# A change to a kernel

A Trainium2 kernel in raw Bass. Each change is traced through the code before it is run; then its result is given, and at the end why.

## The inputs

From the reference program:

~~~python
D_MODEL = 1024
BATCH = 1
SEQ = 256
DEPTH = 2
N_EVEN = (DEPTH + 1) // 2
N_ODD = DEPTH // 2
MEM_LEN = 256
NORM_EPS = 1e-6
MLA_HEADS = 8
MLA_NOPE = 64
MLA_ROPE = 32
MLA_QK = MLA_NOPE + MLA_ROPE
MLA_V = 64
MLA_Q_RANK = 384
MLA_KV_RANK = 256
ROPE_BASE = 10000.0
Q_BLOCK = 128
RW_HEADS = 8
RW_HEAD = 64
RW_DIM = RW_HEADS * RW_HEAD
RW_DECAY_LORA = 64
RW_AAA_LORA = 64
RW_GATE_LORA = 128
RW_LN_EPS = 64e-5
MLA_IN = MLA_Q_RANK + MLA_KV_RANK + MLA_ROPE
RW_IN = 3 * RW_DIM + RW_DECAY_LORA + RW_AAA_LORA + RW_GATE_LORA
EVEN_IN = MLA_IN + RW_IN
EVEN_MIX = MLA_HEADS * MLA_V + RW_DIM
SSM_INNER = 2 * D_MODEL
SSM_HEAD = 64
SSM_HEADS = SSM_INNER // SSM_HEAD
SSM_GROUPS = 4
SSM_STATE = 128
SSM_CONV = 4
SSM_CHUNK = 256
SSM_CONV_DIM = SSM_INNER + 2 * SSM_GROUPS * SSM_STATE
ODD_IN = SSM_INNER + SSM_CONV_DIM + SSM_HEADS
X_HEADS = 4
X_HEAD = 128
X_DIM = X_HEADS * X_HEAD
FFN_HIDDEN = -((-8 * D_MODEL) // (3 * 256)) * 256
EPS = 1e-6
CONV_WIDTH = 4
LRU_BLOCKS = 8
def setup_inputs(seed=0):
    out = dict(first_inputs(seed))
    for name, value in second_inputs(seed + 1).items():
        if name != "x":
            out[name + "_2"] = value
    return out
def setup_inputs(seed=0):
    import zlib
    import numpy as np
    out = dict(_drawn_inputs(seed))
    spreads = {}
    factors = {'mla_q_norm': 3.19,
     'mla_q_hnorm': 3.383,
     'mla_k_hnorm': 4.449,
     'xa_norm_x': 3.919,
     'xa_norm_mem': 2.769,
     'xa_q_hnorm': 3.499,
     'xa_k_hnorm': 3.944,
     'ln_mix_2': 2.69,
     'ln_ffn_2': 2.677,
     'e_lru_b_a_2': 8.0,
     'e_lru_b_i_2': 4.09,
     'e_q_norm_2': 8.0,
     'e_k_norm_2': 8.0,
     'e_sinks_2': 24.368,
     'o_out_norm_2': 21.594}
    for name, (base, spread) in spreads.items():
        noise = np.random.default_rng([zlib.crc32(name.encode()), seed]).standard_normal(out[name].shape)
        drawn = base * np.exp(spread * noise) if base else spread * noise
        out[name] = jnp.asarray(drawn.astype(out[name].dtype))
    for name, factor in factors.items():
        out[name] = (out[name] * factor).astype(out[name].dtype)
    return out
~~~

## The kernel

This version passes the check below. Parts that the changes do not touch are left out, as marked.

~~~python
from contextlib import ExitStack
import numpy as np
import concourse.bass as bass
from concourse import mybir
F32 = mybir.dt.float32
F32R = mybir.dt.float32r
I32 = mybir.dt.int32
U32 = mybir.dt.uint32
ALU = mybir.AluOpType
ACT = mybir.ActivationFunctionType
AX = mybir.AxisListType.X
P = 128
T = 256
TT = T // P
D = 1024
KD = D // P
# ... lines 17 to 56 left out
    at, where = 0, {}
# ... lines 58 to 75 left out
    at, where = 0, {}
# ... lines 77 to 89 left out
def laid_out_experts(inputs):
# ... lines 91 to 94 left out
    w = np.asarray(inputs["o_moe_w_down_2"][0]).reshape(8, 7, 2, 2, P, D)
# ... lines 96 to 105 left out
    def at(self):
        return self.sem, self.count
# ... lines 108 to 113 left out
def build(nc, a, out, stages=None):
    with ExitStack() as ctx:
        def new_semaphore(name):
# ... lines 117 to 120 left out
        h_sb = sb("h", TT * D)
# ... lines 122 to 137 left out
        ARENA = (27040 - SMALL - D // 2 - 8) // 8 * 8
        squares = sb("squares_of_h", D // 2)
        h_sums = sb("sums_of_h", 8)[:, 0:2 * TT].rearrange("p (t n) -> p t n", t=TT)
        arena_base = nc.sbuf_base
        arena = sb("arena", ARENA)
# ... lines 143 to 148 left out
        x_parts = (x_high, x_low)
        PIECES, PIECE = 6, 1024
        piece_ring = nc.alloc_sbuf_tensor_at("pieces_high", [P, PIECES * PIECE], F32R,
                                             offset=arena_base + 4 * (ARENA - KD * T - PIECES * PIECE))
        piece_turn, piece_free = [0], [None] * PIECES
# ... lines 154 to 172 left out
        def room(cols, dt=F32):
            ap = arena[:, top[0]:top[0] + cols]
            top[0] += cols
            assert top[0] <= ARENA, top[0]
            return ap if dt == F32 else ap.bitcast(dt)
# ... lines 178 to 188 left out
        def room3(n, m):
            return room(n * m).rearrange("p (n m) -> p n m", m=m)
        V, S, M, G = (Lane(new_semaphore, n) for n in ("vector", "scalar", "tensor", "gpsimd"))
        block = ctx.enter_context(nc.Block())
        waited = {}
        def unseen(eng, *marks):
            for m in marks:
                if isinstance(m, list):
                    yield from unseen(eng, *m)
                elif m is not None and m[1] > waited.get((eng.engine, m[0].name), 0):
                    waited[eng.engine, m[0].name] = m[1]
                    yield m
        def enter(stage, keep=0, tensor_too=True):
            before = [lane.at() for lane in (V, S, M, G) if lane.count]
            for lane in (V, S, M, G):
# ... lines 204 to 220 left out
            top[0] = keep
# ... lines 222 to 244 left out
        def pass_over_first_slot(loads):
            turn, used = slot_turn[0], 0
            while used < loads:
# ... lines 248 to 252 left out
                if s is slots[0]:
# ... lines 254 to 266 left out
        def transpose_tiles(src, n_k, ready, dst, gain=None, gain_ready=None):
            marks = []
            for k0 in range(0, n_k, 2):
# ... lines 270 to 281 left out
                if gain is None:
# ... lines 283 to 298 left out
            return V.at() if gain is not None else S.at()
        def transpose_split(src, n_k, ready, high, low, gain, gain_ready, between=None):
            for k0 in range(0, n_k, 2):
                ks = range(k0, min(k0 + 2, n_k))
                if between is not None and k0 == n_k // 2:
                    between()
                bank = take_bank()
                @block.tensor
                def _(pe):
                    for due in unseen(pe, bank.free, ready(k0) if callable(ready) else ready):
                        pe.wait_ge(*due)
                    for k in ks:
                        for t in range(TT):
                            at = (k - k0) * T + t * P
                            last = pe.transpose(bank.ap[:, at:at + P], src[:, t, k * P:(k + 1) * P], ident)
                    last.then_inc(*M.tick())
                turned = M.at()
                part = lambda k: bank.ap[:, (k - k0) * T:(k - k0 + 1) * T]
                @block.scalar
                def _(act):
                    for due in unseen(act, gain_ready):
                        act.wait_ge(*due)
                    act.wait_ge(*turned)
                    for k in ks:
                        if gain is None:
                            act.copy(high[:, k, :], part(k)).then_inc(*S.tick())
                        else:
                            act.activation(high[:, k, :], part(k), ACT.Identity, scale=gain[:, k:k + 1]).then_inc(*S.tick())
                rounded = S.at()
                @block.vector
                def _(dve):
                    for due in unseen(dve, gain_ready):
                        dve.wait_ge(*due)
                    dve.wait_ge(*rounded)
                    for k in ks:
                        rest = high[:, k, :].bitcast(F32)
                        if gain is None:
                            dve.tensor_tensor(low[:, k, :], part(k), rest, ALU.subtract).then_inc(*V.tick())
                        else:
                            dve.scalar_tensor_tensor(out=low[:, k, :], in0=part(k), scalar=gain[:, k:k + 1], in1=rest,
                                                     op0=ALU.mult, op1=ALU.subtract).then_inc(*V.tick())
                bank.free = V.at()
            return V.at()
        def reciprocal_root(x, n, ready):
            @block.gpsimd
            def _(pool):
                for due in unseen(pool, ready):
                    pool.wait_ge(*due)
                pool.tensor_tensor(x, x, const("minus_half")[:, 0:n], ALU.pow).then_inc(*G.tick())
            return G.at()
        def row_rstd(src, n, ready, eps=EPS):
# ... lines 350 to 366 left out
        def sum_squares(t, half):
            added = V.at()
            @block.scalar
            def _(act):
# ... lines 371 to 373 left out
                act.activation(squares[:], h[:, t, half * 512:(half + 1) * 512], ACT.Square, scale=D ** -0.5,
# ... lines 375 to 385 left out
        def scaled_h(scaled):
            rstd, have = rstd_of_h()
            marks = []
            @block.vector
            def _(dve):
                dve.wait_ge(*have)
                for half in range(2):
# ... lines 393 to 395 left out
                    marks.append(V.at())
            return lambda k0: marks[k0 // 4]
        def norm_rows(src, n, ready, eps=EPS):
# ... lines 399 to 407 left out
        def norm_turned(src, n, ready, dst, gain, gain_ready, early=None, between=None):
            if early is None:
# ... lines 410 to 417 left out
        def project(lhs, n_k, w, n_cols, ready, take, first_col=0, rows=P, loaded=None):
            chunk = 512 if n_k <= 8 else 256
            for c0 in range(0, n_cols, chunk):
                n = min(chunk, n_cols - c0)
                if loaded is None:
                    slot, view, _, landed = load_weights(w[:, first_col + c0:first_col + c0 + n], (rows, n_k, n))
                else:
                    slot, view, _, landed = loaded
                    view = view[:, :, c0:c0 + n]
                for t in range(TT):
# ... lines 428 to 437 left out
                    bank.free = take(bank.ap[:, 0:n], M.at(), t, c0, n)
        on_pool = [True]
        def split_piece(view, low_view, shape, landed, after=None):
            at = piece_turn[0] % PIECES
# ... lines 442 to 445 left out
            def _(act):
                for due in unseen(act, landed, piece_free[at], after):
# ... lines 448 to 450 left out
            def take_rest():
                if at % 2 or not on_pool[0]:
# ... lines 453 to 458 left out
                def _(pool):
                    pool.wait_ge(*rounded)
                    pool.tensor_tensor(low_view, view, high.bitcast(F32), ALU.subtract).then_inc(*G.tick())
                return G.at()
            return high, at, take_rest
        def run_ahead(i, count, split_one, split, parts_ready):
            if 0 <= i + PIECES - 1 < count and i + PIECES - 1 not in split:
                split_one(i + PIECES - 1)
            if 0 <= i + PIECES - 2 < count and i + PIECES - 2 not in parts_ready:
                parts_ready[i + PIECES - 2] = split[i + PIECES - 2][2]()
        def project_parts(lhs, n_k, w, n_cols, ready, take, first_col=0, after=None, during={}):
            rows = P
            chunk = 512 if n_k <= 8 else 256
            pieces, split, parts_ready = [], {}, {}
            for c0 in range(0, n_cols, chunk):
                n = min(chunk, n_cols - c0)
                each = max(1, PIECE // n)
                pieces += [(c0, n, k0, min(k0 + each, n_k)) for k0 in range(0, n_k, each)]
            slot_of_chunk = {}
            def split_one(i):
                c0, n, k0, k1 = pieces[i]
                if k0 == 0:
                    slot_of_chunk[c0] = load_weights(w[:, first_col + c0:first_col + c0 + n], (rows, n_k, n))
                _, view, low, landed = slot_of_chunk[c0]
                split[i] = split_piece(view[:, k0:k1, :], low[:, k0:k1, :], (rows, k1 - k0, n), landed, after)
# ... lines 484 to 491 stand in the diff
                run_ahead(i, len(pieces), split_one, split, parts_ready)
                if k0 == 0:
                    two = [take_bank() for _ in range(TT)]
                slot, _, low, _ = slot_of_chunk[c0]
                high, at, _ = split[i]
                @block.tensor
                def _(pe):
                    for due in unseen(pe, [b.free for b in two], ready, parts_ready[i]):
                        pe.wait_ge(*due)
                    for k in range(k0, k1):
                        for t in range(TT):
                            tok = slice(t * P, (t + 1) * P)
                            last = passes(pe, two[t].ap[:, 0:n], tuple(x[0:rows, k, tok] for x in lhs),
                                          (high[:, k - k0, :], low[:, k, :]), start=(k == 0), stop=(k == n_k - 1))
                    last.then_inc(*M.tick())
                piece_free[at] = slot.free = M.at()
                if k1 == n_k:
                    for t in range(TT):
                        two[t].free = take(two[t].ap[:, 0:n], slot.free, t, c0, n)
                if i in during:
                    during[i]()
# ... lines 513 to 516 left out
        def project_few(parts, n, ready, dst, turned_sb=None):
            slot, low, high, at, parts_ready = parts
            turned_sb = room(T) if turned_sb is None else turned_sb
            bank, bank2 = take_bank(), take_bank()
            @block.tensor
            def _(pe):
                for due in unseen(pe, bank.free, ready, parts_ready):
# ... lines 524 to 551 left out
        def copy_out(dst):
            def take(ps, mark, t, c0, n):
# ... lines 554 to 565 left out
            return take
# ... lines 567 to 573 left out
        def both():
            return [V.at(), S.at()]
# ... lines 576 to 614 left out
        def attention(q, k, v, heads, d, dv, scale, y, ready, mask=None, causal=False, sink=None):
# ... lines 616 to 639 left out
            def scores(i):
# ... lines 641 to 654 left out
                def _(dve):
                    for due in unseen(dve, have, weights.get(i - 2), sum_used.get(i - 4)):
                        dve.wait_ge(*due)
                    if mask is not None:
# ... lines 659 to 665 left out
                    if sink is not None:
# ... lines 667 to 672 left out
                def _(act):
# ... lines 674 to 678 left out
                    if sink is not None:
                        act.activation(sm["es"], sm["nm"], ACT.Exp, bias=sink[:, i:i + 1]).then_inc(*S.tick())
                weights[i] = S.at()
            def turn_weights(i):
# ... lines 683 to 685 left out
                def _(dve):
                    for due in unseen(dve, weights[i]):
                        dve.wait_ge(*due)
                    if sink is not None:
# ... lines 690 to 742 left out
        def paired_attention(qkv, H, KVH, N, scale, y, ready, mask, sink, during):
# ... lines 744 to 753 left out
            def _(pool):
                for due in unseen(pool, ready):
                    pool.wait_ge(*due)
                for t in range(TT):
                    pool.tensor_copy(twice[:, t].rearrange("p j (s n) -> p j s n", s=2),
                                     qkv[:, t, H * N:HK * N].rearrange("p (j n) -> p j n", n=N).unsqueeze(2).to_broadcast([P, KVH, 2, N])
                                     ).then_inc(*G.tick())
            doubled = G.at()
# ... lines 762 to 891 left out
            for n in range(pairs + 3):
# ... lines 893 to 900 left out
                if n < len(during):
                    during[n]()
            return V.at()
        def invert(groups, during={}):
# ... lines 905 to 918 left out
            for n, s in enumerate(LEVELS):
                for g in groups:
                    @block.gpsimd
                    def _(pool):
                        for due in unseen(pool, g["ready"], g.get("level_used")):
                            pool.wait_ge(*due)
                        pool.tensor_tensor(r4(g["NL"]), g["NT"], wide(const(f"level{s}")), ALU.mult).then_inc(*G.tick())
                    level = G.at()
# ... lines 927 to 944 left out
                    g["y_have"] = S.at()
                final = n == len(LEVELS) - 1
                for g in groups:
                    bz, bzt = take_bank(), take_bank()
                    @block.tensor
                    def _(pe):
                        for due in unseen(pe, bz.free, bzt.free, g["y_have"]):
# ... lines 952 to 970 left out
                if n in during:
                    during[n]()
        def mla_and_rwkv():
            QR, KVR, RO, NO, HD = 384, 256, 32, 64, 96
            H = 8
            RW = 512
            MI = QR + KVR + RO
            IN = MI + 3 * RW + 256
# ... lines 979 to 982 left out
            proj = room3(TT, IN)
            y = room3(TT, D)
            keep = top[0]
            def x_turned(first_piece):
                normed = norm_turned(h, D, dict(enumerate(x_landed)), x_parts, g_in, columns_landed, between=first_piece)
# ... lines 988 to 995 left out
            project_parts(x_parts, KD, a["ev_w_in"][0], IN, x_turned, copy_out(proj))
            have = both()
# ... lines 998 to 1012 left out
            mem_ready = memory_once()
            top[0] = keep
# ... lines 1015 to 1058 left out
            write_shift = rwkv_shift(proj[:, :, MI:IN], have)
            loaded, mu = rwkv_load(have, uq[0])
            top[0] = before_norms
            s1, s1_ready = norm_rows(proj[:, :, 0:QR], QR, have)
            s2, s2_ready = norm_rows(proj[:, :, QR:QR + KVR], KVR, have)
            n1 = transpose_tiles(s1, 3, s1_ready, cqT, g_q, params_landed)
            n2 = transpose_tiles(s2, 2, s2_ready, ckvT, g_kv, params_landed)
            shifted = write_shift(loaded[0], mu)
            project(cqT, 3, a["mla_w_uq"][0], H * HD, n1, copy_out(q), loaded=uq)
            q_have = both()
            uq[0].free = [uq[0].free, shifted]
# ... lines 1070 to 1072 left out
            project(ckvT, 2, a["mla_w_ukv"][0], H * 128, n2, copy_out(kv), loaded=ukv)
            kv_have = both()
            for half in range(2):
                product = memory_product(0, half, mem_ready[0], shifted)
# ... lines 1077 to 1082 left out
            def _(pool):
                for due in unseen(pool, kv_have):
                    pool.wait_ge(*due)
                for t in range(TT):
                    pool.tensor_copy(kh[t][:, :, 0:NO], kvh[t][:, :, 0:NO]).then_inc(*G.tick())
                    pool.tensor_copy(kh[t][:, :, NO:HD], proj[:, t, QR + KVR:MI].unsqueeze(1).to_broadcast([P, H, RO])
                                     ).then_inc(*G.tick())
            k_have = G.at()
# ... lines 1091 to 1093 left out
                for t in range(TT):
                    cos, sin = (x[:, t, :].unsqueeze(1).to_broadcast([P, H, 16]) for x in tables)
                    rotated = rotate(xh[t][:, :, NO:NO + 16], xh[t][:, :, NO + 16:HD], cos, sin, None,
                                     [done_q, done_k, rope_ready, V.at()], hs)
            top[0] = before_norms
# ... lines 1099 to 1114 stand in the diff
        def rwkv_load(have, shared):
            RW = 512
            par = Params("rwkv", by_sync=True)
            @block.sync
            def _(sp):
                for due in unseen(sp, have):
                    sp.wait_ge(*due)
            mu = par.load(shared.ap[:, SLOT - 3 * RW - 256:SLOT], a["rw_mu"][0].partition_broadcast(P))
            top[0] = ARENA - 3 * RW - 6 * RW
            w2a2 = room(RW)
            for j, n in enumerate(("rw_w2", "rw_a2")):
                par.load(w2a2[64 * j:64 * j + 64, :], a[n][0])
            g2 = par.load(room(RW), a["rw_g2"][0])
            names = ("rw_w0", "rw_a0", "rw_k_k", "rw_k_a", "rw_ln_g", "rw_ln_b")
            dead_rows = arena[:, top[0]:top[0] + 4 * RW]
            rows = {n: par.rows(a[n][0], RW) for n in names}
            r_k = par.rows(a["rw_r_k"][0].rearrange("h n -> (h n)"), RW)
            return (par, rows, r_k, w2a2, g2, dead_rows), mu
        def rwkv_shift(p, have):
            slot = take_slot()
            assert slot is memory_slot
# ... lines 1136 to 1154 left out
            def write(par, mu):
                @block.vector
                def _(dve):
                    for due in unseen(dve, (shift_sem, 64)):
                        dve.wait_ge(*due)
                    dve.wait_ge(*par.landed())
                    dve.wait_ge(*zeroed)
                    dve.tensor_tensor(prev, prev, p, ALU.subtract).then_inc(*V.tick())
                    dve.wait_ge(*V.at())
                    dve.tensor_tensor(prev, prev, mu.unsqueeze(1).to_broadcast([P, TT, wide]), ALU.mult).then_inc(*V.tick())
                    dve.wait_ge(*V.at())
# ... lines 1166 to 1176 stand in the diff
            lora = p[:, :, 3 * RW:]
            @block.scalar
            def _(act):
                for due in unseen(act, shifted):
                    act.wait_ge(*due)
                act.activation(lora[:, :, 0:64], lora[:, :, 0:64], ACT.Tanh).then_inc(*S.tick())
# ... lines 1183 to 1185 left out
            for j in range(2):
# ... lines 1187 to 1197 left out
                def _(dve):
                    for due in unseen(dve, shifted):
# ... lines 1200 to 1234 left out
            product = memory_half(0)
# ... lines 1236 to 1243 left out
            scratch = room3(TT, RW)
            by_head = lambda x: x.rearrange("p t (h n) -> p (t h) n", n=N)
            both_tiles = lambda x: x.unsqueeze(1).to_broadcast([P, TT, RW])
# ... lines 1247 to 1263 left out
            def _(dve):
                dve.tensor_scalar(scratch, lr, 1.0, None, ALU.subtract).then_inc(*V.tick())
                dve.wait_ge(*V.at())
                dve.tensor_tensor(scratch, scratch, both_tiles(rows["rw_k_a"]), ALU.mult).then_inc(*V.tick())
                dve.wait_ge(*V.at())
# ... lines 1269 to 1275 stand in the diff
                pool.wait_ge(*keys_have)
                pool.tensor_tensor(rk, r, k, ALU.mult).then_inc(*G.tick())
            unscaled_read = G.at()
            @block.gpsimd
            def _(pool):
                pool.wait_ge(*unscaled_read)
                pool.tensor_tensor(rk, rk, both_tiles(r_k), ALU.mult).then_inc(*G.tick())
            rk_have = G.at()
# ... lines 1284 to 1289 left out
            up, down = room3(TT, RW), room3(TT, RW)
# ... lines 1291 to 1365 left out
            idle = [None, None]
# ... lines 1367 to 1369 left out
            for t in range(TT):
                groups = [dict(work[g], mv=work[g]["TTm"].rearrange("p (h n) -> p h n", h=4)) for g in range(2)]
                copied = []
                def turn_pair(i):
# ... lines 1374 to 1384 left out
                    def _(act):
                        for due in unseen(act, turned, idle[0], idle[1], scaled):
# ... lines 1387 to 1390 left out
                def pair_scores(i):
# ... lines 1392 to 1403 left out
                    for g in range(2):
                        @block.vector
                        def _(dve):
                            for due in unseen(dve, have, idle[g]):
# ... lines 1408 to 1429 left out
                def sum_bonus():
                    @block.vector
                    def _(dve):
                        for due in unseen(dve, rk_have):
                            dve.wait_ge(*due)
                        dve.tensor_reduce(bonus, by_head(rk), AX, ALU.add).then_inc(*V.tick())
# ... lines 1436 to 1474 left out
                for g, w in enumerate(groups):
# ... lines 1476 to 1497 left out
                    idle[g] = M.at()
# ... lines 1499 to 1507 left out
                            dve.tensor_tensor(state[half[g], :].rearrange("p (h n) -> p h n", h=4),
                                              bank2.ap[half[g], 0:256].rearrange("p (h n) -> p h n", h=4),
                                              carry[half[g], :].unsqueeze(2).to_broadcast([N, 4, N]),
                                              ALU.mult).then_inc(*V.tick())
                        bank2.free = V.at()
# ... lines 1513 to 1518 stand in the diff
            yh = [y[:, t, :].rearrange("p (h n) -> p h n", n=N) for t in range(TT)]
            vh = [v[:, t, :].rearrange("p (h n) -> p h n", n=N) for t in range(TT)]
            sv = stats.rearrange("p (t h) -> p t h", t=TT)
            bv = bonus.rearrange("p (t h) -> p t h", t=TT)
            spare = kk
# ... lines 1524 to 1526 left out
            def _(dve):
                for due in unseen(dve, out_ready, idle[0], idle[1]):
# ... lines 1529 to 1535 left out
                    dve.tensor_tensor(yh[t], yh[t], wide(sv[:, t, :]), ALU.subtract).then_inc(*V.tick())
                dve.wait_ge(*V.at())
                dve.tensor_tensor(spare, y, y, ALU.mult).then_inc(*V.tick())
                dve.wait_ge(*V.at())
                for t in range(TT):
                    dve.tensor_reduce(sv[:, t, :], sh[t], AX, ALU.add).then_inc(*V.tick())
# ... lines 1542 to 1547 stand in the diff
                for t in range(TT):
                    dve.tensor_tensor(yh[t], yh[t], wide(sv[:, t, :]), ALU.mult).then_inc(*V.tick())
                    dve.tensor_tensor(sh[t], vh[t], wide(bv[:, t, :]), ALU.mult).then_inc(*V.tick())
                dve.wait_ge(*V.at())
                dve.tensor_tensor(y, y, both_tiles(rows["rw_ln_g"]), ALU.mult).then_inc(*V.tick())
                dve.tensor_tensor(spare, spare, both_tiles(rows["rw_ln_b"]), ALU.add).then_inc(*V.tick())
# ... lines 1554 to 1558 left out
        def project_turned(w, first_col, n_tiles, ready, take):
            behind = []
            for c0 in range(0, n_tiles, 4):
                slot, view, _, landed = load_weights(w[:, first_col + c0 * P:first_col + (c0 + 4) * P], (P, KD, 4 * P))
                for j in range(4):
# ... lines 1564 to 1573 left out
                    bank.free = take(c0 + j, bank.ap[:, 0:T], M.at())
# ... lines 1575 to 1580 left out
        def turned_parts(w, first_col, n_tiles):
            split, parts_ready, loaded = {}, {}, {}
            def split_one(i):
                c0, j = i // 4 * 4, i % 4
                if j == 0:
                    loaded[c0] = load_weights(w[:, first_col + c0 * P:first_col + (c0 + 4) * P], (P, KD, 4 * P))
                _, view, low, landed = loaded[c0]
                cols = slice(j * P, (j + 1) * P)
                split[i] = split_piece(view[:, :, cols], low[:, :, cols], (P, KD, P), landed)
            def early():
                for i in range(2):
                    split_one(i)
                for i in range(2):
                    parts_ready[i] = split[i][2]()
            def product(w, first_col, n_tiles, ready, take):
                behind = []
                for i in range(1 - PIECES, 0):
                    run_ahead(i, n_tiles, split_one, split, parts_ready)
                for i in range(n_tiles):
                    run_ahead(i, n_tiles, split_one, split, parts_ready)
                    slot, _, low, _ = loaded[i // 4 * 4]
                    high, at, _ = split[i]
# ... lines 1603 to 1605 left out
                    def _(pe):
                        for due in unseen(pe, bank.free, ready, parts_ready[i]):
# ... lines 1608 to 1613 left out
                    bank.free = take(i, bank.ap[:, 0:T], M.at())
# ... lines 1615 to 1621 left out
        def conv_project(w, first_col, n_tiles, taps, bias, params_ready, ready, func, finish, turned_by=project_turned):
# ... lines 1623 to 1625 left out
            def take(i, ps, mark):
                b = i % 4
                @block.vector
                def _(dve):
                    for due in unseen(dve, mark, params_ready, raw_free[b]):
                        dve.wait_ge(*due)
                    if bias is not None:
# ... lines 1633 to 1642 left out
                def squash(dst, after):
                    @block.scalar
                    def _(act):
                        for due in unseen(act, after):
# ... lines 1647 to 1655 left out
            turned_by(w, first_col, n_tiles, ready, take)
# ... lines 1657 to 1709 left out
        def mamba():
# ... lines 1711 to 1722 left out
            top[0] = keep = -(-top[0] // 8) * 8
# ... lines 1724 to 1749 left out
            split, parts_ready, loaded = {}, {}, {}
            def split_one(n):
                kind, i = items[n]
                at = (kind, i // 4)
                j = i % 4
                if at not in loaded:
                    if kind == "tile":
                        loaded[at] = load_weights(w_in[:, i * P:(i + 4) * P], (P, KD, 4 * P))
                    else:
                        loaded[at] = load_weights(w_out[i * P:(i + 4) * P, :], (P, 4, D))
                _, view, low_view, landed = loaded[at]
                if kind == "tile":
                    cols = slice(j * P, (j + 1) * P)
                    split[n] = split_piece(view[:, :, cols], low_view[:, :, cols], (P, KD, P), landed)
                else:
                    split[n] = split_piece(view[:, j:j + 1, :], low_view[:, j:j + 1, :], (P, 1, D), landed)
            few = []
            def early():
                few.append(split_few(w_in, INNER + CONV, NH))
                for n in range(2):
                    split_one(n)
                for n in range(2):
                    parts_ready[n] = split[n][2]()
            after_rooms, top[0] = top[0], keep
            normed = norm_turned(h, D, None, x_parts, g_in, params_landed, early)
            top[0] = after_rooms
            dt_have = project_few(few[0], NH, normed, dt, xdt[:, 0, 0:T])
            for n in range(1 - PIECES, 0):
                run_ahead(n, len(items), split_one, split, parts_ready)
            def tile_product(n, bank):
                i = items[n][1]
                j = i % 4
                slot, _, low_view, _ = loaded["tile", i // 4]
                piece, at, _ = split[n]
                @block.tensor
                def _(pe):
                    for due in unseen(pe, bank.free, normed, parts_ready[n]):
# ... lines 1787 to 1830 left out
            def scale_group(g, ready):
                turned = S.at()
                @block.gpsimd
                def _(pool):
# ... lines 1835 to 1837 left out
                    for t in range(TT):
                        part = by_head(xdt[:, t, g * 512:(g + 1) * 512])
                        pool.tensor_tensor(part, part, dt[:, t, 8 * g:8 * g + 8].unsqueeze(2).to_broadcast([P, 8, HDM]),
                                           ALU.mult).then_inc(*G.tick())
                scaled[g] = G.at()
# ... lines 1843 to 1881 left out
            def decays(p):
# ... lines 1883 to 1916 left out
                def _(pool):
# ... lines 1918 to 1920 left out
                    for e in range(2):
                        pool.tensor_tensor(seg[b][e], seg[b][e], cb[g % 2], ALU.mult).then_inc(*G.tick())
                seg_ready[p] = cb_free[g % 2] = G.at()
# ... lines 1924 to 1987 left out
            def group_root(g):
# ... lines 1989 to 2007 left out
                def _(pool):
                    pool.wait_ge(*mean)
                    pool.tensor_tensor(small_r[:, :, g], small_r[:, :, g], const("minus_half")[:, 0:TT], ALU.pow).then_inc(*G.tick())
                root[g] = G.at()
            front = fronts["cross1"] = cross_front(1)
            def out_product(n, k):
                g, j = k // 4, k % 4
                slot, _, low_view, _ = loaded["out", g]
                piece, at, _ = split[n]
                @block.tensor
                def _(pe):
                    for due in unseen(pe, [banks[m].free for m in range(4)], parts_ready[n], squared[k], parts_low[k]):
# ... lines 2020 to 2028 left out
                if j == 3:
                    have = M.at()
                    def add():
                        for half in range(2):
                            for t in range(TT):
# ... lines 2034 to 2041 left out
                                banks[m].free = front["added"][t, half] = V.at()
                        if g == GR - 1:
                            for t in range(TT):
                                front["square"](t, 0)
                            front["turn_half"](0)
                            front["turn_half"](1)
                            for t in range(TT):
                                front["square"](t, 1)
# ... lines 2050 to 2053 left out
            for n in range(24):
                run_ahead(n, len(items), split_one, split, parts_ready)
# ... lines 2056 to 2074 left out
            def consume(n):
                run_ahead(n, len(items), split_one, split, parts_ready)
# ... lines 2077 to 2109 left out
        def cumulate(x, n, ready, cumT=None):
            cum = room3(TT, n)
            cumT = room(T) if cumT is None else cumT
# ... lines 2113 to 2143 left out
        def cross(layer):
            H, N = 4, 128
            gq, gk = row_param("xa_q_hnorm", layer), row_param("xa_k_hnorm", layer)
            front = fronts[f"cross{layer}"]
            xT = front["xT"]
# ... lines 2149 to 2168 left out
            def take(ps, mark, t, c0, n):
# ... lines 2170 to 2184 left out
            assert top[0] <= front["at"], top[0]
            project(xT, KD, a["xa_wq"][layer], H * N, front["x_ready"], take)
            pass_over_first_slot(1)
            slot, wo, _, landed = load_weights(a["xa_wo"][layer], (P, H, D))
# ... lines 2189 to 2205 left out
            copied, weights, scales, turned_p, y_have = {}, {}, {}, {}, {}
# ... lines 2207 to 2288 left out
            def values(i):
# ... lines 2290 to 2304 left out
                bank.free = y_have[i] = V.at()
            summed = {}
            def output(i):
                @block.tensor
                def _(pe):
                    for due in unseen(pe, y_have[i], landed, [b.free for b in sums_of] if i == 0 else None):
# ... lines 2311 to 2325 left out
            front = fronts[f"ffn{layer}"] = ffn_front(f"ffn{layer}", ("ffn_norm", layer), ffn_src(layer))
            front["begin"](None)
            for half in range(2):
                for t in range(TT):
                    sums_of[t * 2 + half].free = front["add"](sums_of[t * 2 + half].ap, summed[t, half], t, half)
            for t in range(TT):
                front["square"](t, 0)
            front["turn_half"](0)
            front["turn_half"](1)
            for t in range(TT):
                front["square"](t, 1)
        def memory_once():
            mem = room3(TT, D)
            par = Params("mem")
            par.load(mem, a["mem"][0].rearrange("(t p) d -> p t d", p=P))
            rstd, have = row_rstd(mem, D, par.landed())
# ... lines 2342 to 2378 left out
        def memory_product(layer, half, ready, after):
            lhs = (xT, memT)[layer]
            slot, view, _, landed = load_weights(a["xa_wkv"][layer][:, half * 512:(half + 1) * 512], (P, KD, 512))
            def product(t):
                bank = take_bank()
                @block.tensor
                def _(pe):
                    for due in unseen(pe, bank.free, ready, landed):
                        pe.wait_ge(*due)
                    for k in range(KD):
                        last = pe.matmul(bank.ap, lhs[:, k, t * P:(t + 1) * P], view[:, k, :], start=(k == 0), stop=(k == KD - 1))
                    last.then_inc(*M.tick())
                slot.free = have = M.at()
                def take():
                    @block.scalar
                    def _(act):
                        for due in unseen(act, have, after):
                            act.wait_ge(*due)
                        act.copy(memory_kv[:, layer, t, half * 512:(half + 1) * 512], bank.ap).then_inc(*S.tick())
                    bank.free = S.at()
                return take
            return product
        F = 2816
        fronts = {}
# ... lines 2403 to 2413 left out
        def residual_sums():
# ... lines 2415 to 2423 left out
            def square(t, half):
                @block.scalar
                def _(act):
                    for due in unseen(act, S.at(), added[t, half]):
                        act.wait_ge(*due)
                    act.activation(squares[:], h[:, t, half * 512:(half + 1) * 512], ACT.Square, scale=D ** -0.5,
                                   accum_out=h_sums[:, t, half:half + 1]).then_inc(*S.tick())
            return added, add, square
        def cross_front(layer):
            g = column_param("xa_norm_x", layer)
            at = ARENA - 2 * KD * T - UNIT - KD * T
            xT = arena[:, at:at + KD * T].rearrange("p (k t) -> p k t", t=T)
            added, add, square = residual_sums()
            x_ready = []
            def turn_half(half):
                for k0 in range(half * 4, half * 4 + 4, 2):
                    bank = take_bank()
                    @block.tensor
                    def _(pe):
                        for due in unseen(pe, bank.free, [added[t, half] for t in range(TT)]):
                            pe.wait_ge(*due)
                        for k in (k0, k0 + 1):
                            for t in range(TT):
                                at = (k - k0) * T + t * P
                                last = pe.transpose(bank.ap[:, at:at + P], h[:, t, k * P:(k + 1) * P], ident)
                        last.then_inc(*M.tick())
                    turned = M.at()
                    part = lambda k: bank.ap[:, (k - k0) * T:(k - k0 + 1) * T]
                    if k0 % 4 == 0:
                        @block.scalar
                        def _(act):
                            act.wait_ge(*turned)
                            for k in (k0, k0 + 1):
                                act.activation(xT[:, k, :], part(k), ACT.Identity, scale=g[:, k:k + 1]).then_inc(*S.tick())
                        bank.free = S.at()
                    else:
                        @block.vector
                        def _(dve):
                            dve.wait_ge(*turned)
                            for k in (k0, k0 + 1):
                                dve.tensor_scalar(xT[:, k, :], part(k), g[:, k:k + 1], None, ALU.mult).then_inc(*V.tick())
                        bank.free = V.at()
                    x_ready.append(bank.free)
            return dict(at=at, xT=xT, x_ready=x_ready, added=added, add=add, square=square, turn_half=turn_half)
        def ffn_front(stage, gain, src):
# ... lines 2469 to 2474 left out
            up_landed = [new_semaphore(f"{stage}_up{b}_landed") for b in range(2)]
            up_high, up_low = (new_semaphore(f"{stage}_{n}_done") for n in ("up_high", "up_low"))
            slot = slots[0]
            x_ready = []
            def begin(after):
# ... lines 2480 to 2487 left out
                def _(act):
                    for due in unseen(act, after):
# ... lines 2490 to 2501 left out
            def turn_half(half):
                for k0 in range(half * 4, half * 4 + 4, 2):
# ... lines 2504 to 2532 left out
                    x_ready.append(V.at())
            def take_between(after):
                def take(ps, mark, t, c0, n):
                    half = c0 // 512
                    if t == 0 and half == 0:
                        begin(after)
                    free = add(ps, mark, t, half)
                    if half and t == 0:
                        turn_half(0)
                    if half and t == 1:
                        turn_half(1)
                    square(t, half)
                    return free
                return take
            return dict(high=high, xh=xh, xl=xl, up_landed=up_landed, up_high=up_high, up_low=up_low, x_ready=x_ready,
                        begin=begin, add=add, square=square, turn_half=turn_half, take_between=take_between)
        def swiglu(stage, src, n_pairs):
            front = fronts[stage]
            xh, xl, x_ready, up_landed, up_high, up_low = (
                front[n] for n in ("xh", "xl", "x_ready", "up_landed", "up_high", "up_low"))
# ... lines 2553 to 2557 left out
            high = [front["high"], split_room(f"{stage}_weights1_high", UNIT)]
            steps = 2 * n_pairs
            down_landed = [new_semaphore(f"{stage}_down{b}_landed") for b in range(2)]
            up_done, scaled_done, silu_done, product_done, hh_done, hl_done, down_done = (
                new_semaphore(f"{stage}_{n}_done") for n in ("up", "scaled", "silu", "product", "hidden_high", "hidden_low", "down"))
# ... lines 2563 to 2567 left out
            wg, wu, wd = ([cut(u, *part) for u in units] for part in ((0, 2048, 256), (2048, 4096, 256), (4096, 6144, D)))
            gate_w, up_w, down_w = ([(cut(high[b], *part), cut(low[b], *part)) for b in range(2)]
                                    for part in ((0, 2048, 256), (2048, 4096, 256), (4096, 6144, D)))
# ... lines 2571 to 2601 left out
            def _(pe):
                def up(i, first, j):
# ... lines 2604 to 2610 left out
                    for which, w in enumerate((gate_w, up_w)):
                        if j % 2 == 0:
                            pe.wait_ge(up_low, i * 4 + (j + which + 1))
                        for k in range(KD):
                            for due in unseen(pe, x_ready[k // 2]):
# ... lines 2616 to 2726 left out
        def experts_by_tile():
# ... lines 2728 to 2738 left out
            xh, xl = split_room("moe_rows_high", D), split_room("moe_rows_low", D)
# ... lines 2740 to 2749 left out
            silu, hid, y_sb = room(C), room(C), room(D)
            rows = room3(TT, D)
# ... lines 2752 to 2765 left out
            def _(dve):
                dve.wait_ge(*normed)
                dve.wait_ge(*par_row.landed())
                dve.tensor_tensor(rows, rows, g_row.unsqueeze(1).to_broadcast([P, TT, D]), ALU.mult).then_inc(*V.tick())
# ... lines 2770 to 2885 left out
                dve.tensor_reduce(token[:, 0:1], const("before"), AX, ALU.add).then_inc(*V.tick())
# ... lines 2887 to 3154 left out
            def _(pool):
                def released_after(n):
                    if n is not None:
# ... lines 3158 to 3182 left out
        def lru_and_window():
# ... lines 3184 to 3203 left out
            keep = top[0]
            normed = norm_turned(h, D, None, xT, g_in, params_landed, lambda: None)
# ... lines 3206 to 3214 left out
            qkv_have = both()
# ... lines 3216 to 3228 left out
            x_ready = S.at()
# ... lines 3230 to 3235 left out
            def take(i, ps, mark):
# ... lines 3237 to 3241 left out
            project_turned(a["e_w_in_2"][0], LW, NT4, normed, take)
            gate_ready = S.at()
            r, gi = room3(NT4, T), room3(NT4, T)
            for i in range(NT4):
                bank = take_bank()
                @block.tensor
                def _(pe):
                    for due in unseen(pe, bank.free, x_ready, qkv_have):
# ... lines 3250 to 3329 left out
            front = fronts["ffn2"] = ffn_front("ffn2", ("ln_ffn_2", 0), dense_src)
            project(yT, KD, a["e_w_out_2"][0], D, [turned, lru_ready],
                    front["take_between"]([turned, lru_ready, V.at(), M.at(), G.at()]))
        def deltanet():
# ... lines 3334 to 3349 left out
            keep = top[0]
# ... lines 3351 to 3353 left out
            split, parts_ready, loaded = {}, {}, {}
            def split_one(n):
                kind, i = items[n]
                at, j = (kind, i // 4), i % 4
                if at not in loaded:
                    w, c = {"tile": (w_in, 0), "gate": (w_in, 3 * W), "out": (w_out, 0)}[kind]
                    loaded[at] = load_weights(w[:, c + i // 4 * 512:c + i // 4 * 512 + 512], (P, KD, 512))
                _, view, low, landed = loaded[at]
                if kind == "tile":
                    cols = slice(j * P, (j + 1) * P)
                    split[n] = split_piece(view[:, :, cols], low[:, :, cols], (P, KD, P), landed)
                else:
                    ks = slice(2 * j, 2 * j + 2)
                    split[n] = split_piece(view[:, ks, :], low[:, ks, :], (P, 2, 512), landed)
            few = []
            def early():
                few.append(split_few(w_in, 4 * W, 2 * H))
                for n in range(2):
                    split_one(n)
                for n in range(2):
                    parts_ready[n] = split[n][2]()
            normed = norm_turned(h, D, None, x_parts, g_in, params_landed, early)
            top[0] = keep
# ... lines 3377 to 3379 left out
            for n in range(1 - PIECES, 0):
                run_ahead(n, len(items), split_one, split, parts_ready)
            def tile_product(i):
                slot, _, low, _ = loaded["tile", i // 4]
                high, at, _ = split[i]
# ... lines 3385 to 3387 left out
                def _(pe):
                    for due in unseen(pe, bank.free, normed, parts_ready[i]):
# ... lines 3390 to 3484 left out
            marks = {}
            def decays():
# ... lines 3487 to 3528 left out
                marks["rows"] = [have, rate]
# ... lines 3530 to 3535 left out
                marks["exp"] = S.at()
                yield
            steps = decays()
            for i in range(24 + 3):
                if i < 24:
                    run_ahead(i, len(items), split_one, split, parts_ready)
# ... lines 3542 to 3548 left out
            conv_have = both()
            def token_product(n, lhs, ready, take):
                kind, i = items[n]
                run_ahead(n, len(items), split_one, split, parts_ready)
                if i % 4 == 0:
                    marks["banks"] = [take_bank() for _ in range(TT)]
                two = marks["banks"]
                slot, _, low, _ = loaded[kind, i // 4]
                high, at, _ = split[n]
                @block.tensor
                def _(pe):
                    for due in unseen(pe, [b.free for b in two], ready, parts_ready[n]):
# ... lines 3561 to 3569 left out
                if i % 4 == 3:
                    for t in range(TT):
                        two[t].free = take(two[t].ap, have, t, i // 4 * 512, 512)
# ... lines 3573 to 3583 left out
            def _(pool):
                pool.wait_ge(*gate_have)
                for t in range(TT):
                    gt = gab[:, t, 0:W].rearrange("p (h n) -> p h n", n=N)
                    pool.tensor_tensor(gt, gt, g_out.unsqueeze(1).to_broadcast([P, H, N]), ALU.mult).then_inc(*G.tick())
# ... lines 3589 to 3601 left out
            idle = [conv_have, conv_have]
# ... lines 3603 to 3623 left out
            for t in range(TT):
                tok = slice(t * P, (t + 1) * P)
                groups = [dict(work[g], hs=range(4 * g, 4 * g + 4), cols=slice(4 * g * N, 4 * (g + 1) * N)) for g in range(2)]
                for g, w in enumerate(groups):
# ... lines 3628 to 3653 left out
                    def _(pool):
                        for due in unseen(pool, have, idle[g]):
                            pool.wait_ge(*due)
                        pool.tensor_tensor(r4(w["DS"]), r4(w["DT"]), const("before").unsqueeze(1).to_broadcast([P, 4, P]),
                                           ALU.mult).then_inc(*G.tick())
# ... lines 3659 to 3858 left out
~~~

## The check

Each version is built for the chip and then run in the instruction-level simulator with its race detector on. The run must end, and the outputs must be finite and agree with the reference within bounds. A version can fail by a data race, a semaphore race, a deadlock, NaN or inf, wrong values, a read of memory that it has not written, or a refusal by the build. The simulator fills memory that was never written with NaN and refuses most reads of bytes that still belong to an earlier tile.

## Change 1, to the kernel above

~~~diff
--- before.py
+++ after.py
@@ -484,8 +484,18 @@
             def first_piece():
                 split_one(0)
                 parts_ready[0] = split[0][2]()
+            def first_pieces(marks):
+                after.extend(marks)
+                for i in range(PIECES):
+                    split_one(i)
+                def rests():
+                    on_pool[0] = False
+                    for i in range(2):
+                        parts_ready[i] = split[i][2]()
+                    on_pool[0] = True
+                return rests
             if callable(ready):
-                ready = ready(first_piece)
+                ready = ready(first_piece if after is None else first_pieces)
             for i in range(1 - PIECES, 0):
                 run_ahead(i, len(pieces), split_one, split, parts_ready)
             for i, (c0, n, k0, k1) in enumerate(pieces):
@@ -1099,16 +1109,20 @@
             attention(lambda t, i: qh[t][:, i, :], lambda t, i: kh[t][:, i, :], lambda t, i: kvh[t][:, i, NO:128],
                       H, HD, 64, HD ** -0.5, lambda i: y[:, :, i * 64:(i + 1) * 64], rotated,
                       mask=const("causal"), causal=True)
-            rwkv(proj[:, :, MI:IN], y[:, :, RW:2 * RW], keep, loaded, lambda half: memory_product(1, half, mem_ready[1], shifted))
-            y_have = both()
-            turned = transpose_split(y, KD, y_have, *x_parts, None, None)
-            front = fronts["cross0"] = cross_front(0)
+            def turned(out_pieces):
+                rwkv(proj[:, :, MI:IN], y[:, :, RW:2 * RW], keep, loaded,
+                     lambda half: memory_product(1, half, mem_ready[1], shifted), out_pieces)
+                x_ready = transpose_split(y, KD, both(), *x_parts, None, None)
+                fronts["cross0"] = cross_front(0)
+                return x_ready
             def take(ps, mark, t, c0, n):
+                front = fronts["cross0"]
                 free = front["add"](ps, mark, t, c0 // 512)
                 if c0 == 0:
                     front["square"](t, 0)
                 return free
-            project_parts(x_parts, KD, a["ev_w_out"][0], D, turned, take, after=y_have, during={5: lambda: front["turn_half"](0)})
+            project_parts(x_parts, KD, a["ev_w_out"][0], D, turned, take, after=[], during={5: lambda: fronts["cross0"]["turn_half"](0)})
+            front = fronts["cross0"]
             front["turn_half"](1)
             for t in range(TT):
                 front["square"](t, 1)
@@ -1166,11 +1180,12 @@
                     dve.tensor_tensor(p, p, prev, ALU.add).then_inc(*V.tick())
                 return V.at()
             return write
-        def rwkv(p, y, keep, loaded, memory_half):
+        def rwkv(p, y, keep, loaded, memory_half, out_pieces):
             RW, H, N = 512, 8, 64
             enter("rwkv", keep)
             par, rows, r_k, w2a2, g2, dead_rows = loaded
             shifted = None
+            bonus = room(TT * H)
             decay, lr, gate, kk = (room3(TT, RW) for _ in range(4))
             base = top[0]
             r, k, v = (p[:, :, i * RW:(i + 1) * RW] for i in range(3))
@@ -1269,7 +1284,7 @@
                 dve.scalar_tensor_tensor(out=k, in0=scratch, scalar=1.0, in1=k, op0=ALU.add, op1=ALU.mult).then_inc(*V.tick())
             keys_have = V.at()
             top_now, top[0] = top[0], base + 7680
-            bonus, rk = room(TT * H), room3(TT, RW)
+            rk = room3(TT, RW)
             top[0] = top_now
             @block.gpsimd
             def _(pool):
@@ -1513,6 +1528,7 @@
                 if t == 0:
                     state_ready = V.at()
             out_ready = S.at()
+            rest_of_pieces = out_pieces([out_ready, idle[0], idle[1], V.at(), G.at()])
             product = memory_half(1)
             for t in range(TT):
                 product(t)()
@@ -1542,6 +1558,7 @@
                 dve.wait_ge(*V.at())
                 dve.tensor_scalar(stats, stats, 1.0 / N, 64e-5, ALU.mult, ALU.add).then_inc(*V.tick())
             root = reciprocal_root(stats, TT * H, V.at())
+            rest_of_pieces()
             @block.vector
             def _(dve):
                 dve.wait_ge(*root)
~~~

### Trace

1. The hunks in order.
- `project_parts`: new `first_pieces(marks)`. It extends `after`, splits all six ring pieces and returns `rests`, which takes the low parts of pieces 0 and 1 with `on_pool` False. `ready` is called with it when `after` is not None.
- MLA tail: `rwkv`, `transpose_split` and `cross_front(0)` move into a callable `turned`. `after=[]`, and `front` is read from `fronts["cross0"]`.
- `rwkv` signature: gains `out_pieces`; `bonus` (16 columns) is taken before `decay`, so `base` rises by 16.
- `rk` alone now starts at `base + 7680`.
- After `out_ready`: `out_pieces([...])` is called, ahead of `memory_half(1)`.
- After `reciprocal_root`: `rest_of_pieces()`.

2. Names and call order. Could the closures meet an unset name or an empty wait list? `project_parts` reaches `ready(first_pieces)` after its `pieces`, `split` and `parts_ready` exist. `turned` runs `rwkv`, which calls `out_pieces`; `after.extend(marks)` comes before the first `split_one`, so all six pieces see the marks. `unseen` unpacks a list recursively, so a list is a legal mark. `fronts["cross0"]` is set before `turned` returns, hence before `take` or `during[5]` runs. The call for `ev_w_in` has `after=None` and still gets `first_piece`. Closed.

3. Ring trips by hand. `n_cols` = 1024, chunk 512, `each` = 1024 // 512 = 2, so there are 8 pieces, four per chunk. `first_pieces` splits 0 to 5 into six distinct ring places, and `piece_free` holds the old `ev_w_in` products. Pieces 0 and 4 load the two chunks.
 With i = -5 to -1, i + 5 = 0 to 4 is already in `split`, and i + 4 = -1 to 3 takes only the rests of 2 and 3. At i = 0, piece 5 is present and rest 4 is taken. At i = 1, piece 6 reuses the place of piece 0, whose `piece_free[at]` was set to `M.at()` at trip 0. At i = 2, piece 7 reuses piece 1's. The last trip, i = 7, has both indices past the end or filled. No piece is split twice or reused early.

4. Ring bytes against the live rwkv rows. The ring is columns A-8192 to A-2048 (A = `ARENA`). `rwkv_load` begins at A-4608: `w2a2` to A-4096, `g2` to A-3584, `rw_w0` to A-3072, `rw_a0` to A-2560, `rw_k_k` to A-2048, `rw_k_a` to A-1536, `rw_ln_g` to A-1024, `rw_ln_b` to A-512, `r_k` to A. The early writes therefore cover the first five rows. The tail still reads `rw_ln_g` and `rw_ln_b`, both above A-2048. Rows in the ring are used for the setup and scan, before the marks.

5. Scan readers of the ring. Could a scan access still be open when ScalarE writes a high piece? The marks are `out_ready` (S), `idle[0]` and `idle[1]` (M), `V.at()` and `G.at()`. `idle[g] = M.at()` follows each group's products, V covers the state update, and G covers `rk` and the level work. ScalarE's own earlier accesses are bounded by `out_ready = S.at()`, taken just before. Every engine with scan accesses has a mark. Closed for the accesses printed.

6. Tail readers after the marks. The tail touches `y`, `v`, `bonus`, `kk` as `spare`, `gate`, `stats`, and the two ln rows. `v` is in `proj` and `y` follows it, below `keep`. `kk` ends at `base` = `keep` + 16 + 4096. With `proj` 4928 and `y` 2048, `keep` is at least 6976, so `base` is about 11088. The old `bonus` at `base + 7680`, about 18750, could fall in the ring; the new one sits at `keep`, below `decay`. The allocation of `stats` is in left-out lines, so its place cannot be tested.

7. New address of `bonus` and `rk`. Before, with old base b, `bonus` was b+7680 to b+7696 and `rk` b+7696 to b+8720. Now base is b+16, so `rk` is again b+7696 to b+8720: unmoved. Scratch, `up` and `down` rise by 16, as does the end of anything packed up to `base + 7680`, which now meets the start of `rk`. `bonus` is written by `tensor_reduce` over `rk` after `rk_have`, 16 columns for TT * H = 16 outputs, and read by VectorE in the tail. `rk` itself is read in `sum_bonus` inside the scan, before `V.at()` in the marks. Closed.

8. Weight slots. Formerly memory_half(1) loaded first, then the two chunks; now the chunks come first and memory third. Could memory's load land on a chunk slot whose `free` is not yet renewed? That needs a rotation of fewer than three. The first stage already holds `uq`, `ukv`, a shift slot and memory loads, which suggests more, but `load_weights` and the slot count are left out. The total number of loads stays the same, so the turn after the stage is unchanged. `memT` is also read after the ring writes, and its address is in left-out lines.

9. Deadlock question. ScalarE's first split waits for V, M and G counts already issued, and for weights landed. None of those depend on a later ScalarE instruction. The memory products' ScalarE copies queue behind the splits. VectorE then runs the tail and two rests, which wait for `rounded`, earlier on ScalarE. GpSimd performs the root, waiting for V counts before the rests. VectorE waits for `root` after the rests. The chain is acyclic.

10. Rests and engines. With `on_pool[0]` False, both rests go to VectorE by `if at % 2 or not on_pool[0]`. The subtract reads SBUF and writes SBUF, an operand pair already used on either engine. The flag returns to True, its initial value. `reciprocal_root` takes `V.at()` before the rests, so its count does not shift.

11. Transposes. `transpose_split` still gets `both()` after `rwkv`. PE waits for it, ScalarE waits for `turned`, and only then is `high` written, so the ln rows under any `x_parts` overlay are finished with. Main-loop products wait for `parts_ready[i]`, which follows the rounding of piece i. Closed.

12. Weighing. No printed line yields a race, a cycle or a missing writer. The riskiest access is the early ScalarE write over the ring during the normalisation tail; `after.extend(marks)` before `split_one` closes it against the scan, and the moved `bonus` against the tail. `stats`, `memT` and the slot count remain unseen. The forecast is that it passes.

Verdict before the run: it passes the check (chance of passing: 75 in 100).

### Result

The version passed the check.

## Why change 1 passed

A near version read memory that it had not written, or went out of bounds:

~~~text
RuntimeError: Attempt to read data for sbuf tensor arena (id: 15) accessed memory that's potentially conflicting with
  - pieces_high_52 (line 151, 
~~~

From that version to this one:

~~~diff
--- before.py
+++ after.py
@@ -1186,4 +1186,5 @@
             par, rows, r_k, w2a2, g2, dead_rows = loaded
             shifted = None
+            bonus = room(TT * H)
             decay, lr, gate, kk = (room3(TT, RW) for _ in range(4))
             base = top[0]
@@ -1284,5 +1285,5 @@
             keys_have = V.at()
             top_now, top[0] = top[0], base + 7680
-            bonus, rk = room(TT * H), room3(TT, RW)
+            rk = room3(TT, RW)
             top[0] = top_now
             @block.gpsimd
~~~

The weak point is `bonus`. `sum_bonus` writes it during the scan, and the tail still reads it in `dve.tensor_tensor(sh[t], vh[t], wide(bv[:, t, :]), ALU.mult)`. That read now stands after `out_pieces(...)`, whose splits write all six places of `piece_ring`, columns `ARENA` - 8192 to `ARENA` - 2048.

In the near version `bonus` was taken at `base + 7680`, column 18752 if `keep` is 6976. `ARENA` is at most 26520, so the ring starts no higher than 18328 and, with `SMALL` (on a left-out line) at most 5704, `bonus` lay inside it. The message fits: a read of `arena` met bytes now held by `pieces_high_52`. It does not name the instruction, but the two versions differ only in where `bonus` is taken, which also lifts `base` by 16 columns, and the only printed read of `bonus` is the tail's.

Here `bonus = room(TT * H)` stands before `decay`, low in the arena, while `rk` keeps its old columns and may be overwritten because `sum_bonus` has finished with it. `after.extend(marks)` makes each split wait for the scan, and `rw_ln_g` and `rw_ln_b` begin at `ARENA` - 1536, above the ring. The rule, that most reads of bytes now held by another tensor are refused, comes from the check and the message.

The trace in hindsight. Steps 6 and 7 decided it: the old `bonus` could fall in the ring, the new one sits below `decay`, and `rk` does not move. Step 4 places the two ln rows above the ring, and step 5 orders the scan before the splits. Recounted: six places from `ARENA` - 8192 to `ARENA` - 2048, eight pieces, `base` 11088 at the smallest `keep`, `rk` at old base + 7696 in both versions. Steps 6 and 8 left `stats`, `memT` and the slot count open, on left-out lines; the pass settles all three for the checker, not for the chip. Step 5 rests partly on scan lines left out.

To carry over. When a prefetch into a ring that overlays an arena is moved ahead of a tail, list every buffer the tail still reads and compare its columns with the ring; a wait on the earlier work does not protect a value read later.
